# A change to a kernel

A Trainium2 kernel in Tile. Each change is traced through the code before it is run; then its result is given, and at the end why.

## The inputs

From the reference program:

~~~python
D_MODEL = 1024
BATCH = 1
SEQ = 256
DEPTH = 2
CHUNK = 64
N_MIXERS = 2
N_A_LAYERS = (DEPTH + 1) // 2
N_B_LAYERS = DEPTH // 2
N_VRES = max(N_B_LAYERS - 1, 0)
PLE_DIM = 256
D_FF = 2816
RMS_EPS = 1e-6
GMLP_BLOCK = 128
GMLP_WIDTH = 2 * D_MODEL
GMLP_GROUPS = 8
GMLP_GROUP_DIM = GMLP_WIDTH // GMLP_GROUPS
LN_EPS = 1e-5
RWKV_HEAD_DIM = 64
RWKV_HEADS = D_MODEL // RWKV_HEAD_DIM
DECAY_LORA = 64
AAA_LORA = 64
MV_LORA = 32
GATE_LORA = 160
GN_EPS = 64e-5
kernel_name = "hybrid_gmlp_rwkv7_macaron_trunk"
_drawn_inputs = setup_inputs
def setup_inputs(seed: int = 0) -> dict:
    key = jax.random.key(seed)
    ks = iter(jax.random.split(key, 40))
    f32 = jnp.float32
    def nrm(shape, scale):
        return jax.random.normal(next(ks), shape, f32) * scale
    def gain(shape):
        return 1.0 + nrm(shape, 0.05)
    D, E2, E = D_MODEL, 2 * GMLP_WIDTH, GMLP_WIDTH
    NA, NB = N_A_LAYERS, N_B_LAYERS
    return {
        "x": nrm((BATCH, SEQ, D), 1.0),
        "p": nrm((DEPTH, BATCH, SEQ, PLE_DIM), 1.0),
        "norm_g": gain((DEPTH, 8, D)),
        "ffn_w13": nrm((DEPTH, 2, D, 2 * D_FF), D ** -0.5),
        "ffn_w2": nrm((DEPTH, 2, D_FF, D), D_FF ** -0.5),
        "ple_w_gate": nrm((DEPTH, D, D), D ** -0.5),
        "ple_w_proj": nrm((DEPTH, PLE_DIM, D), PLE_DIM ** -0.5),
        "a_w_in": nrm((NA, D, E2), D ** -0.5),
        "a_b_in": nrm((NA, E2), 0.02),
        "a_v_gain": gain((NA, E)),
        "a_w_s": nrm((NA, GMLP_GROUPS, GMLP_BLOCK, GMLP_BLOCK), GMLP_BLOCK ** -0.5),
        "a_b_s": gain((NA, GMLP_GROUPS, GMLP_BLOCK)),
        "a_w_out": nrm((NA, E, D), E ** -0.5),
        "b_mu": jax.random.uniform(next(ks), (NB, 6, D), f32),
        "b_w_in": nrm((NB, 3, D, D), D ** -0.5),
        "b_w0": nrm((NB, D), 0.5),
        "b_w1": nrm((NB, D, DECAY_LORA), D ** -0.5),
        "b_w2": nrm((NB, DECAY_LORA, D), DECAY_LORA ** -0.5),
        "b_a0": nrm((NB, D), 0.1),
        "b_a1": nrm((NB, D, AAA_LORA), D ** -0.5),
        "b_a2": nrm((NB, AAA_LORA, D), AAA_LORA ** -0.5),
        "b_g1": nrm((NB, D, GATE_LORA), D ** -0.5),
        "b_g2": nrm((NB, GATE_LORA, D), GATE_LORA ** -0.5),
        "b_k_k": 0.85 + nrm((NB, D), 0.05),
        "b_k_a": gain((NB, D)),
        "b_r_k": nrm((NB, RWKV_HEADS, RWKV_HEAD_DIM), 0.1),
        "b_lnx": jnp.stack([gain((NB, D)), nrm((NB, D), 0.02)], axis=1),
        "b_w_out": nrm((NB, D, D), D ** -0.5),
        "b_v0": nrm((N_VRES, D), 0.1),
        "b_v1": nrm((N_VRES, D, MV_LORA), D ** -0.5),
        "b_v2": nrm((N_VRES, MV_LORA, D), MV_LORA ** -0.5),
    }
def setup_inputs(seed=0):
    import zlib
    import numpy as np
    out = dict(_drawn_inputs(seed))
    spreads = {}
    factors = {'a_b_in': 2.809, 'b_a0': 2.734, 'b_k_k': 8.0}
    for name, (base, spread) in spreads.items():
        noise = np.random.default_rng([zlib.crc32(name.encode()), seed]).standard_normal(out[name].shape)
        drawn = base * np.exp(spread * noise) if base else spread * noise
        out[name] = __import__('jax').numpy.asarray(drawn.astype(out[name].dtype))
    for name, factor in factors.items():
        out[name] = (out[name] * factor).astype(out[name].dtype)
    return out
~~~

## The kernel

This version passes the check below. Parts that the changes do not touch are left out, as marked.

~~~python
from collections import deque
from contextlib import ExitStack
import numpy as np
import concourse.bass as bass
import concourse.tile as tile
from concourse import mybir
F32 = mybir.dt.float32
F32R = mybir.dt.float32r
AF = mybir.ActivationFunctionType
ALU = mybir.AluOpType
AX = mybir.AxisListType
D = 1024
T = 256
NB = 2
KT = 8
DFF = 2816
FC = 11
H = 16
N = 64
NCH = 4
PLE = 256
DECAY = float(np.exp(-0.5))
CMID = 0.5 * DECAY
def _fit(fn, deg):
    n = deg + 1
    x = 0.5 + 0.5 * np.cos(np.pi * (np.arange(n) + 0.5) / n)
    return [float(c) for c in np.linalg.solve(np.vander(x, n, increasing=True), fn(x))]
CE = _fit(lambda q: np.cosh(CMID * np.sqrt(q)), 3)
CO = _fit(lambda q: np.sinh(CMID * np.sqrt(q)) / np.sqrt(q), 2)
SE, SO = CE[3] ** 0.5, CO[2] ** 0.5
BE, BO = CE[2] / (2 * SE), CO[1] / (2 * SO)
KE, KO = CE[1] - BE * BE, CO[0] - BO * BO
class Trunk:
    NSLOT = 20
    def __init__(self, ctx, tc, io):
# ... lines 36 to 39 left out
        ep = lambda name, bufs=1, **k: ctx.enter_context(tc.tile_pool(name=name, bufs=bufs, **k))
# ... lines 41 to 49 left out
        self.banks = deque(f"P{i}" for i in range(8))
# ... lines 51 to 58 left out
        self.lpool = 0
        self.rn = [None, None]
        self.pq = {}
    def slot(self, name, dt=F32):
        tag = self.free.popleft()
        self.uid += 1
        t = self.slots.tile([128, 2048], dt, name=f"{name}_{self.uid}", tag=tag)
        self.held[id(t)] = (tag, t)
        return t
    def drop(self, *ts):
        for t in ts:
            self.free.append(self.held.pop(id(t))[0])
    def bank(self, name):
        tag = self.banks.popleft()
        self.uid += 1
        t = self.pp.tile([128, 512], F32, name=f"{name}_{self.uid}", tag=tag)
        self.held[id(t)] = (tag, t)
        return t
    def unbank(self, *ts):
        for t in ts:
            self.banks.append(self.held.pop(id(t))[0])
    def small(self, cols, name, bufs=2, dt=F32):
        return self.sp.tile([128, cols], dt, name=name, tag=name, bufs=bufs)
    def emit_dma(self):
        i = self.n_dma
        src, p, n = self.units[i]
        t = self.rawp.tile([128, 1024], F32, name="raw", tag="raw")
        self.nc.sync.dma_start(t[:p, :n], src)
        self.raw[i] = t
        self.n_dma += 1
# ... lines 89 to 97 left out
        eng = self.nc.gpsimd if self.lpool and i % self.lpool == 0 else self.nc.vector
# ... lines 99 to 103 left out
    def pump(self, k, reserve=0, ahead=12):
        while k > 0 and self.n_split < len(self.units) and len(self.free) > reserve \
                and len(self.hl) < ahead:
            self.emit_split()
            k -= 1
    def need(self, i):
        while self.n_split <= i:
            self.emit_split()
        return self.hl[i][1], self.hl[i][2]
    def release(self, i):
        self.drop(self.hl.pop(i)[0])
    def mm3(self, out, lh, ll, rh, rl, start, stop):
        mm = self.nc.tensor.matmul
        mm(out, lhsT=lh, rhs=rh, start=start, stop=False)
        mm(out, lhsT=ll, rhs=rh, start=False, stop=False)
        mm(out, lhsT=lh, rhs=rl, start=False, stop=stop)
    def setup(self):
        nc, io = self.nc, self.io
        c = lambda cols, name, dt=F32: self.cp.tile([128, cols], dt, name=name, tag=name)
# ... lines 123 to 127 left out
        for b in range(NB):
            self.h[b] = hs[:, b * D:(b + 1) * D]
            for q in range(2):
                sl = slice(q * 512, (q + 1) * 512)
                nc.sync.dma_start(self.h[b][:, sl], io["x"][b * 128:(b + 1) * 128, sl])
                if b == 0 and q == 0:
                    nc.sync.dma_start(self.gT, io["gT"])
            if b == 0:
                while self.n_dma < min(4, len(self.units)):
                    self.emit_dma()
        self.mhalf = c(16, "mhalf")
        nc.vector.memset(self.mhalf, -0.5)
        self.ones = c(128, "ones")
        nc.vector.memset(self.ones, 1.0)
        nc.scalar.activation(self.small(1, "pre", 1), self.ones[:, 0:1], AF.Silu)
    def store(self, b, lo, hi):
        self.nc.sync.dma_start(self.io["out"][b * 128:(b + 1) * 128, lo:hi], self.h[b][:, lo:hi])
    def gain_tile(self, row):
        g = self.gp.tile([128, D], F32, name="gbc", tag="gbc")
        self.nc.sync.dma_start(g, row.partition_broadcast(128))
        return g
    def rsqrt_sum(self, name, a, eps, b=None):
        nc = self.nc
        r = self.small(1, name, 4)
        if b is None:
            nc.gpsimd.tensor_scalar(r, a, eps, None, op0=ALU.add)
        else:
            nc.gpsimd.tensor_scalar(r, a, b, eps, op0=ALU.add, op1=ALU.add)
        nc.gpsimd.tensor_tensor(r, r, self.mhalf[:, 0:1], op=ALU.pow)
        return r
    def sq_sum(self, src, scale, acc):
        n = src.shape[-1]
        j = self.sp.tile([128, 512], F32, name="junk", tag="junk", bufs=1)
        self.nc.scalar.activation(j[:, :n], src, AF.Square, scale=scale, accum_out=acc)
    def post_norm(self, b, halves, g, half_step):
        nc = self.nc
        f = 2.0 if half_step else 1.0
        ss = self.small(2, "ss", 4)
        for k in range(2):
            self.sq_sum(halves[k], f / 32.0, ss[:, k:k + 1])
        r = self.rsqrt_sum("rpost", ss[:, 0:1], f * f * 1e-6, ss[:, 1:2])
        for k in range(2):
            sl = slice(k * 512, (k + 1) * 512)
            tmp = self.small(512, "pn", 3)
            nc.vector.scalar_tensor_tensor(tmp, halves[k], r, g[:, sl], op0=ALU.mult, op1=ALU.mult)
            nc.vector.tensor_tensor(self.h[b][:, sl], self.h[b][:, sl], tmp, op=ALU.add)
        self.pre_norm(b)
    def pre_norm(self, b):
        if self.last:
            return
        ss = self.small(2, "ssp", 4)
        for k in range(2):
            self.sq_sum(self.h[b][:, k * 512:(k + 1) * 512], 1.0 / 32.0, ss[:, k:k + 1])
        self.rn[b] = self.rsqrt_sum("rpre", ss[:, 0:1], 1e-6, ss[:, 1:2])
    def transpose_split(self, src, dst, gcol=None, nkt=KT):
        nc = self.nc
        for k0 in range(0, nkt, 4):
            n = min(4, nkt - k0)
            ps = self.bank("tr")
            for k in range(n):
                nc.tensor.transpose(ps[:, k * 128:(k + 1) * 128], src[:, (k0 + k) * 128:(k0 + k + 1) * 128], self.ident)
            if gcol is None:
                v = ps[:, :n * 128].rearrange("p (k t) -> p k t", t=128)
                hi, lo = (d[:, k0:k0 + n, :] for d in dst)
                done = nc.scalar.copy(hi, v), nc.vector.tensor_tensor(lo, v, hi.bitcast(F32), op=ALU.subtract)
            else:
                for k in range(n):
                    v = ps[:, k * 128:(k + 1) * 128]
                    gc = self.gT[:, gcol * 8 + k0 + k:gcol * 8 + k0 + k + 1]
                    hi, lo = (d[:, k0 + k, :] for d in dst)
                    done = (nc.scalar.activation(hi, v, AF.Copy, scale=gc),
                            nc.vector.scalar_tensor_tensor(lo, v, gc, hi.bitcast(F32), op0=ALU.mult, op1=ALU.subtract))
            self.unbank(ps)
        return done
    def xslots(self):
        t = [self.slot("xT", F32R) for _ in range(2)]
        v = [q.rearrange("p (k t) -> p k t", t=T) for q in t]
        return t, [[q[:, :, b * 128:(b + 1) * 128] for q in v] for b in range(NB)]
    def ffn_units(self, f):
# ... lines 207 to 211 left out
        def put(d, c, l):
            d[c] = base + len(u)
            u.extend(l)
        put(at13, 0, w13(0))
        put(at13, 1, w13(1))
        for c in range(2, FC):
            put(at13, c, w13(c))
            put(at2, c - 2, w2(c - 2))
        put(at2, FC - 2, w2(FC - 2))
        put(at2, FC - 1, w2(FC - 1))
        self.units.extend(u)
        return at13, at2
    def ffn(self, l, j, at, filler=None):
# ... lines 225 to 229 left out
        acc = {}
        def start(b):
            if b == 0:
                q, v = self.xslots()
                xs.extend(q)
                xT.extend(v)
            self.transpose_split(self.h[b], xT[b], gcol)
            if self.rn[b] is None:
                self.pre_norm(b)
            rstd[b] = self.rn[b]
# ... lines 240 to 243 left out
        hv = lambda c: ring[c % 4 // 2][:, c % 2]
        xv = [q.rearrange("p (k t) -> p k t", t=T) for q in xs]
        hc_of = {}
        def A(c, b, mid=None):
            ps = self.bank("mm")
            for u in range(4):
                if u == 3 and mid:
                    mid(1)
                wh, wl = self.need(at13[c] + u)
                for q in range(2):
                    k = 2 * u + q
                    sl = slice(q * 512, (q + 1) * 512)
                    self.mm3(ps, xT[b][0][:, k, :], xT[b][1][:, k, :], wh[:, sl], wl[:, sl], k == 0, k == KT - 1)
                if b == 1:
                    self.release(at13[c] + u)
            sg = self.small(256, "k1", 6)
            hc = self.small(256, "k1", 6)
            nc.scalar.activation(sg, ps[:, :256], AF.Silu, scale=rstd[b])
            nc.vector.scalar_tensor_tensor(hc, ps[:, 256:], rstd[b], sg, op0=ALU.mult, op1=ALU.mult)
            self.unbank(ps)
            hc_of[c, b] = hc
        def TR(c, b):
            v = hv(c)[:, :, :, b * 128:(b + 1) * 128]
            self.transpose_split(hc_of.pop((c, b)), (v[:, 0], v[:, 1]), None, 2)
        def rows():
            ps = self.bank("rb")
            for b in range(NB):
                d = self.small(256, "k1", 6)
                nc.vector.tensor_scalar(d[:, :128], self.ident, rstd[b], None, op0=ALU.mult)
                nc.tensor.matmul(ps[:, b * 128:(b + 1) * 128], lhsT=self.ones, rhs=d[:, :128], start=True, stop=True)
            r = self.small(256, "yc", 4)
            nc.scalar.copy(r, ps[:, :T])
            self.unbank(ps)
            return r
        def AT(c):
            ps = [self.bank("mm") for _ in range(2)]
            for u in range(4):
                wh, wl = self.need(at13[c] + u)
                for q in range(2):
                    k = 2 * u + q
                    for j in range(2):
                        for i in range(2):
                            sl = slice(q * 512 + i * 256 + j * 128, q * 512 + i * 256 + j * 128 + 128)
                            self.mm3(ps[j][:, i * T:(i + 1) * T], wh[:, sl], wl[:, sl], xv[0][:, k, :], xv[1][:, k, :],
                                     k == 0 and i == 0, k == KT - 1 and i == 1)
                self.release(at13[c] + u)
                if u % 2:
                    self.pump(1, self.room)
            for j in range(2):
                z = self.small(512, "pn", 3)
                sg = self.small(256, "k1", 6)
                nc.vector.tensor_tensor(z.rearrange("p (i t) -> p i t", i=2), ps[j].rearrange("p (i t) -> p i t", i=2),
                                        rbc.unsqueeze(1).to_broadcast([128, 2, T]), op=ALU.mult)
                self.unbank(ps[j])
                nc.scalar.activation(sg, z[:, :T], AF.Silu)
                nc.vector.tensor_tensor(sg, sg, z[:, T:], op=ALU.mult)
                hi, lo = hv(c)[:, 0, j, :], hv(c)[:, 1, j, :]
                nc.scalar.copy(hi, sg)
                nc.vector.tensor_tensor(lo, sg, hi.bitcast(F32), op=ALU.subtract)
        def Dn(c, b):
            if b not in acc:
                acc[b] = [self.bank("acc") for _ in range(2)]
            v = hv(c)[:, :, :, b * 128:(b + 1) * 128]
            for k in range(2):
                wh, wl = self.need(at2[c] + k)
                for n in range(2):
                    sl = slice(n * 512, (n + 1) * 512)
                    self.mm3(acc[b][n], v[:, 0, k, :], v[:, 1, k, :], wh[:, sl], wl[:, sl],
                             c == 0 and k == 0, c == FC - 1 and k == 1)
                if b == 1:
                    self.release(at2[c] + k)
        P = lambda k: self.pump(k, self.room)
        A(0, 0); P(2); A(1, 0, start); P(1)
        g = self.gain_tile(self.io["norm_g"][l, 1 + 4 * j:2 + 4 * j, :])
        TR(0, 0)
        A(0, 1); P(2); TR(1, 0)
        rbc = rows()
        A(1, 1); P(2); TR(0, 1)
        for c in range(2, FC):
            AT(c); P(1)
            if c == 2:
                TR(1, 1)
            if c < FC - 1:
                Dn(c - 2, 0); P(2)
                Dn(c - 2, 1); P(1)
        self.drop(*xs)
        Dn(FC - 3, 0)
        Dn(FC - 2, 0)
        Dn(FC - 1, 0)
        self.post_norm(0, acc[0], g, True)
        self.unbank(*acc[0])
        P(2)
        Dn(FC - 3, 1)
        P(2)
        Dn(FC - 2, 1)
        P(2)
        nxt(0)
        Dn(FC - 1, 1)
        self.drop(*rs)
        if filler is not None:
            filler()
        self.post_norm(1, acc[1], g, True)
        self.unbank(*acc[1])
        yield
    def ple_units(self, l):
        io = self.io
        base = len(self.units)
        for k in range(2):
            self.units.append((io["wp"][l, k * 128:(k + 1) * 128, :], 128, D))
        at = len(self.units)
        for k in range(KT):
            self.units.append((io["wg"][l, k * 128:(k + 1) * 128, :], 128, D))
        return base, at
    def ple_load(self, l):
        nc = self.nc
        pT = self.slot("pT", F32R)
        pr = self.rawp.tile([128, 1024], F32, name="raw", tag="raw")[:, :512]
        nc.sync.dma_start(pr, self.io["pT"][l])
        nc.scalar.copy(pT[:, :512], pr)
        nc.vector.tensor_tensor(pT[:, 512:1024], pr, pT[:, :512].bitcast(F32), op=ALU.subtract)
        return pT
    def ple_proj(self, l, base):
        nc = self.nc
        pT = self.ple_load(l)
        v = pT[:, :1024].rearrange("p (s k t) -> p s k t", s=2, k=2)
        q = self.slot("pq")
        for b in range(NB):
            for n in range(2):
                sl = slice(n * 512, (n + 1) * 512)
                ps = self.bank("pp")
                for k in range(2):
                    wh, wl = self.need(base + k)
                    ts = slice(b * 128, (b + 1) * 128)
                    self.mm3(ps, v[:, 0, k, ts], v[:, 1, k, ts], wh[:, sl], wl[:, sl], k == 0, k == 1)
                nc.scalar.copy(q[:, b * D + n * 512:b * D + (n + 1) * 512], ps)
                self.unbank(ps)
        for k in range(2):
            self.release(base + k)
        self.drop(pT)
        self.pq[l] = q
    def ple(self, l, base):
        nc = self.nc
        xs, xT, rstd = [], [], [None, None]
        def start(b):
            if b == 0:
                q, v = self.xslots()
                xs.extend(q)
                xT.extend(v)
            rstd[b] = self.rn[b]
            self.transpose_split(self.h[b], xT[b], l * 8 + 6)
# ... lines 394 to 397 left out
        def G(b):
            ps = [self.bank("gate") for _ in range(2)]
            for k in range(KT):
                wh, wl = self.need(base + k)
                for n in range(2):
                    sl = slice(n * 512, (n + 1) * 512)
# ... lines 404 to 414 left out
        def E(b, ps):
            hv = []
            for n in range(2):
                gt = self.small(512, "pn", 3)
                nc.scalar.activation(gt, ps[n], AF.Sigmoid, scale=rstd[b])
                qv = q[:, b * D + n * 512:b * D + (n + 1) * 512]
                nc.vector.tensor_tensor(qv, qv, gt, op=ALU.mult)
                hv.append(qv)
            self.unbank(*ps)
            self.post_norm(b, hv, g, False)
# ... lines 425 to 469 left out
        order = [4, 5, 6, 7, 0, 1]
        at, out = {}, {}
        def put(d, c, l):
            d[c] = len(self.units)
            self.units.extend(l)
# ... lines 475 to 485 left out
    def gmlp(self, plan):
        nc, io = self.nc, self.io
        at, out = plan
        xs, xT, rstd = [], [], [None, None]
        def start(b):
            if b == 0:
                q, v = self.xslots()
                xs.extend(q)
                xT.extend(v)
            rstd[b] = self.rn[b]
            self.transpose_split(self.h[b], xT[b], 2)
# ... lines 497 to 507 left out
        bs = self.sp.tile([128, 8], F32, name="bsT", tag="bsT", bufs=1)
# ... lines 509 to 513 left out
        bias, ut, yT, acc = {}, {}, {}, {}
        vH, vL = [None, None], [None, None]
        def Z(c, b, dst, mid=None):
            if c not in bias:
                bias[c] = self.sp.tile([128, 512], F32, name="bin", tag="pn", bufs=3)
# ... lines 519 to 533 left out
        def V(c, b, mid=None):
            d = vn[b][:, (c - 4) * 512:(c - 3) * 512]
            Z(c, b, d, mid)
            nc.vector.bn_stats(stats[b][:, (c - 4) * 6:(c - 3) * 6], d)
        def LN(b, c):
# ... lines 539 to 545 left out
            if (c, "g") not in bias:
                bias[c, "g"] = self.sp.tile([128, 512], F32, name="vg", tag="pn", bufs=3)
# ... lines 548 to 553 left out
        def U(c, b):
            ut[c, b] = us[b][:, c * 512:(c + 1) * 512]
            Z(c, b, ut[c, b])
        def S(c, b):
            ps = self.bank("s")
            for q in range(2):
                gq = 2 * c + q
                sl = slice(gq * 256, (gq + 1) * 256)
                self.mm3(ps[:, q * 256:(q + 1) * 256], wsv[:, 0, gq, :], wsv[:, 1, gq, :], vH[b][:, sl], vL[b][:, sl], True, True)
            u = ut[c, b]
            for q in range(2):
                sl = slice(q * 256, (q + 1) * 256)
                nc.vector.scalar_tensor_tensor(u[:, sl], ps[:, sl], bs[:, 2 * c + q:2 * c + q + 1], u[:, sl], op0=ALU.add, op1=ALU.mult)
            self.unbank(ps)
        def TR(c, b):
            if c not in yT:
                yT[c] = self.slot("yT", F32R)
            v = yv(c, b)
            self.transpose_split(ut[c, b], (v[:, 0], v[:, 1]), None, 4)
        def yv(c, b):
            return yT[c][:, b * 1024:(b + 1) * 1024].rearrange("p (s k t) -> p s k t", s=2, t=128)
        def Dn(c, b):
            if b not in acc:
                acc[b] = [self.bank("acc") for _ in range(2)]
            v = yv(c, b)
            for k in range(4):
                wh, wl = self.need(out[c] + k)
                for n in range(2):
                    sl = slice(n * 512, (n + 1) * 512)
                    self.mm3(acc[b][n], v[:, 0, k, :], v[:, 1, k, :], wh[:, sl], wl[:, sl],
                             c == 0 and k == 0, c == 3 and k == 3)
                if b == 1:
                    self.release(out[c] + k)
                    self.pump(1)
                    if c == 3 and k == 1:
                        nxt(0)
            if b == 1:
                self.drop(yT.pop(c))
        P = self.pump
        V(4, 0); P(2); V(5, 0, start); P(1)
# ... lines 594 to 596 left out
        V(7, 0); P(2); V(7, 1); P(2)
        LN(0, 0); LN(1, 0)
        us.extend(self.slot("u") for _ in range(NB))
        U(0, 0); P(1); LN(0, 1); U(0, 1); P(1); LN(1, 1)
        U(1, 0); P(1); LN(0, 2); LN(1, 2); U(1, 1); P(1); LN(0, 3); LN(1, 3)
        self.drop(*vn)
        S(0, 0); S(0, 1)
        U(2, 0); P(2); TR(0, 0); U(2, 1); P(2); TR(0, 1)
        S(1, 0); S(1, 1)
        Dn(0, 0); P(2); Dn(0, 1)
        U(3, 0); P(2); TR(1, 0); U(3, 1); P(2); TR(1, 1)
        S(2, 0); S(2, 1)
        self.drop(*xs)
        Dn(1, 0); P(2); Dn(1, 1)
        TR(2, 0)
        S(3, 0); S(3, 1)
        Dn(2, 0)
        TR(3, 0)
        Dn(3, 0)
        TR(2, 1); TR(3, 1)
        self.drop(*vH, *vL, *us, ws)
        self.post_norm(0, acc[0], g, False)
        self.unbank(*acc[0])
        Dn(2, 1); P(2); Dn(3, 1)
        self.post_norm(1, acc[1], g, False)
        self.unbank(*acc[1])
        yield
    def rwkv_units(self):
        io = self.io
        at = {}
        def put(n, l):
            at[n] = len(self.units)
            self.units.extend(l)
        rows = lambda n: [(io["wrkv"][n, k * 128:(k + 1) * 128, :], 128, D) for k in range(KT)]
        put("k", rows(1))
        put("l1", [(io["w1a1"], 128, 1024)])
        put("l2", [(io["w2a2"], 128, 1024)])
        put("r", rows(0))
        put("v", rows(2))
        put("g1", [(io["g1"][q], 128, 640) for q in range(2)])
        put("g2", [(io["g2"][0:128, :], 128, D), (io["g2"][128:160, :], 32, D)])
        put("o", [(io["bwout"][k * 128:(k + 1) * 128, :], 128, D) for k in range(KT)])
        return at
    def rwkv(self, at):
        nc, io = self.nc, self.io
        mm = nc.tensor.matmul
        V, S, G = nc.vector, nc.scalar, nc.gpsimd
        cp, dp = self.rcp, self.rdp
        ct = lambda cols, name, dt=F32: cp.tile([128, cols], dt, name=name, tag=name)
        P = lambda k, res: self.pump(k, res)
        g8 = lambda t: t.rearrange("p (m t) -> p m t", t=T)
        EV, OD = slice(0, 64), slice(64, 128)
        half = (EV, OD)
        X = {}
        mu = lambda n, k: X["chT"][:, n * 8 + k:n * 8 + k + 1]
        vec = lambda n: X["chT"][:, 48 + n * 8:56 + n * 8]
        place = {1: 0, 3: 4, 4: 0, 0: 4, 2: 0, 5: 4}
        def xent(n, i):
            i += place[n]
            return X["xr"][i // 2][:, (i % 2) * 1024:(i % 2 + 1) * 1024].rearrange("p (s k t) -> p s k t", s=2, k=2)
        def xprod(n, pr, lo=0, hi=T, eng=None):
            tv = self.small(512, "pn", 3).rearrange("p (k t) -> p k t", k=2)[:, :, lo:hi]
            x = xent(n, pr)
            hv, dv = g8(X["hnT"]), g8(X["dxT"])
            for q in range(2):
                k = 2 * pr + q
                V.scalar_tensor_tensor(tv[:, q], dv[:, k, lo:hi], mu(n, k), hv[:, k, lo:hi], op0=ALU.mult, op1=ALU.add)
            S.copy(x[:, 0, :, lo:hi], tv)
            xlow()
            pend.append((eng or V, x[:, 1, :, lo:hi], tv, x[:, 0, :, lo:hi]))
        pend = []
        L = {}
        def behind(*names):
            c = ExitStack()
            for n in names:
                c.enter_context(self.tc.issue_after(L[n].ins))
            return c
        def xlow():
            while pend:
                eng, xl, tv, xh = pend.pop()
                i = eng.tensor_tensor(xl, tv, xh.bitcast(F32), op=ALU.subtract)
                if eng is V:
                    L["x"] = i
# ... lines 680 to 710 left out
        self.lpool = 2
        chT, hsel, mk, hnT, dxT, xr = (X[n] for n in ("chT", "hsel", "mk", "hnT", "dxT", "xr"))
        w0h = ct(16, "w0h")
# ... lines 714 to 747 left out
        def knorm(b, ps):
# ... lines 749 to 751 left out
            for q in range(2):
                V.tensor_tensor(kkn[:, q * 512:(q + 1) * 512], ps[q], kkbc[:, q * 512:(q + 1) * 512], op=ALU.mult)
                j = self.sp.tile([128, 512], F32, name="junk", tag="junk", bufs=1)
# ... lines 755 to 760 left out
        def kscale(b):
            k3 = kb[b][:, D:].rearrange("p (h t) -> p h t", t=64)
            G.tensor_tensor(k3, k3, ks[b].unsqueeze(2).to_broadcast([128, 16, 64]), op=ALU.mult)
        def ktr(b):
            for i, dst in enumerate((g8(kT), g8(kk))):
                for q in range(2):
                    ps = self.bank("tr")
                    for k in range(4):
                        o = i * D + (4 * q + k) * 128
                        nc.tensor.transpose(ps[:, k * 128:(k + 1) * 128], kb[b][:, o:o + 128], self.ident)
                    (S.copy if i or not b else V.tensor_copy)(dst[:, 4 * q:4 * q + 4, b * 128:(b + 1) * 128], ps.rearrange("p (k t) -> p k t", t=128))
                    self.unbank(ps)
            self.drop(kb[b])
# ... lines 774 to 779 left out
        kT, kk = self.slot("kT"), self.slot("kk")
# ... lines 781 to 783 left out
        wh, wl = self.need(at["l1"])
# ... lines 785 to 803 left out
        tw, av = self.slot("tw"), self.slot("a")
        wh, wl = self.need(at["l2"])
# ... lines 806 to 810 left out
        def low(j, g):
# ... lines 812 to 816 left out
            for q in range(2):
                m = 2 * g + q
                if j == 0:
                    S.activation(g8(tw)[:, m], ps[:, q * T:(q + 1) * T], AF.Tanh, bias=w0h[:, m:m + 1], scale=0.5)
                else:
                    S.activation(g8(av)[:, m], ps[:, q * T:(q + 1) * T], AF.Sigmoid, bias=vec(1)[:, m:m + 1])
            self.unbank(ps)
        q2, eo = self.slot("q2"), self.slot("eo")
        def scan(d, o):
            V.tensor_copy(hd(zt), hd(d))
            V.memset(hd(d), 0.0)
            V.tensor_tensor_scan(o, d, zt, 0.0, op0=ALU.mult, op1=ALU.add)
        def poly(i):
            sl = slice(i * 1024, (i + 1) * 1024)
            t, q, e, o = tw[:, sl], q2[:, sl], eo[:, :1024], eo[:, 1024:]
            return [
                lambda: S.activation(q, t, AF.Square),
                lambda: S.activation(e, q, AF.Square, scale=SE, bias=cb[:, 0:1]),
                lambda: S.activation(o, q, AF.Square, scale=SO, bias=cb[:, 1:2]),
                lambda: V.scalar_tensor_tensor(e, e, KE, q, op0=ALU.add, op1=ALU.mult),
                lambda: L.update(p=V.scalar_tensor_tensor(o, o, KO, t, op0=ALU.add, op1=ALU.mult)),
                lambda: V.scalar_tensor_tensor(q, e, CE[0], o, op0=ALU.add, op1=ALU.subtract),
                lambda: V.scalar_tensor_tensor(e, e, CE[0], o, op0=ALU.add, op1=ALU.add),
                lambda: scan(q, t),
                lambda: V.tensor_scalar(gC3[:, i * 16:(i + 1) * 16], c3(t)[:, :, N - 1:N], cm ** N, None, op0=ALU.mult),
                lambda: scan(e, q),
            ]
        def ab(i):
            sl = slice(i * 1024, (i + 1) * 1024)
            V.tensor_tensor(bt[:, sl], bt[:, sl], q2[:, sl], op=ALU.mult)
            ki, gi = c3(kk[:, sl]), c3(tw[:, sl])
            V.scalar_tensor_tensor(ki[:, :, 1:N], ki[:, :, 1:N], -1.0 / cm, gi[:, :, 0:N - 1], op0=ALU.mult, op1=ALU.mult)
            V.tensor_scalar(ki[:, :, 0:1], ki[:, :, 0:1], -1.0 / cm, None, op0=ALU.mult)
        steps = deque()
        def step(n):
            while n and steps:
                steps.popleft()()
                n -= 1
        for i in range(2):
            steps.extend(poly(i))
            steps.append(lambda i=i: ab(i))
        self.lpool = 0
        for g in range(4):
            low(0, g)
            xprod(0, g)
            if g == 0:
                knorm(1, p1)
            if g == 1:
                step(1)
        xlow()
        kscale(0)
        step(2)
        P(1, 2)
        ktr(0)
        for g in range(4):
            low(1, g)
            P(1, 2)
        step(4)
        kscale(1)
        ktr(1)
        self.release(at["l2"])
        bt = self.slot("bt")
        for i in range(4):
            sl = slice(i * 512, (i + 1) * 512)
            G.tensor_tensor(bt[:, sl], kk[:, sl], av[:, sl], op=ALU.mult)
        psr = [self.bank("r") for _ in range(4)]
        for k in range(KT):
            x = xent(0, k // 2)
            wh, wl = self.need(at["r"] + k)
            if k == 4:
                xr[:2] = [self.slot("xr", F32R) for _ in range(2)]
            for m in range(KT):
                ms = slice(m * 128, (m + 1) * 128)
                self.mm3(psr[m // 2][:, (m % 2) * T:(m % 2 + 1) * T], wh[:, ms], wl[:, ms], x[:, 0, k % 2, :], x[:, 1, k % 2, :],
                         k == 0 and m % 2 == 0, k == KT - 1 and m % 2 == 1)
            self.release(at["r"] + k)
            if k == 2:
                self.lpool = 2
            step(2)
            if k > 3:
                xprod(2, k - 4, eng=G)
            P(1, 3)
        xlow()
        step(99)
        self.drop(eo)
        gam, kt, ta = tw, q2, kk
        for m in range(KT):
            S.activation(g8(av)[:, m], g8(av)[:, m], AF.Identity, scale=vec(3)[:, m:m + 1], bias=w0h[:, 8 + m:9 + m])
        G.tensor_tensor(kT, kT, av, op=ALU.mult)
        self.drop(av)
        mx = self.slot("mx")
        blk = lambda t: t.rearrange("p (a b) -> p a b", b=32)
        md, mo = mx[:, :1024], mx[:, 1024:]
        for j in range(2):
            pd, po = self.bank("m"), self.bank("m")
            for i in range(16):
                p, c = 4 * j + i // 4, i % 4
                for h in range(2):
                    lo, hi = slice(0, 32), slice(32, 64)
                    b_, a_ = c4(bt)[half[h], p, c], c4(ta)[half[h], p, c]
                    for out, k, rs, cs in ((pd, 0, lo, lo), (pd, 32, hi, hi), (po, 0, lo, hi)):
                        o = h * 64 + k
                        mm(out[o:o + 32, i * 32:(i + 1) * 32], lhsT=b_[:, rs], rhs=a_[:, cs], start=True, stop=True)
            S.copy(md[:, j * 512:(j + 1) * 512], pd)
            for o in (0, 64):
                S.copy(mo[o:o + 32, j * 512:(j + 1) * 512], po[o:o + 32])
            self.unbank(pd, po)
        Wu, Mu, pr_ = blk(zt), blk(wu_[:, 1024:]), blk(md)
        V.memset(hd(zt), 0.0)
        V.memset(zt[:, 0:1024:33], 1.0)
        V.transpose(Mu, blk(md).rearrange("p n t -> p t n"))
        def sub(t0, t1):
            for t in range(t0, t1):
                V.tensor_tensor(pr_[:, :t, :t], Mu[:, t, 0:t].unsqueeze(1).to_broadcast([128, t, t]),
                                Wu[:, 0:t, 0:t].rearrange("p s i -> p i s"), op=ALU.mult)
                L["sub"] = V.tensor_reduce(Wu[:, t, 0:t], pr_[:, :t, :t], axis=AX.X, op=ALU.add)
        V.tensor_tensor(kt, kt, kT, op=ALU.mult)
        for q in range(4):
            xprod(5, q, eng=G)
        xlow()
        self.drop(hnT, dxT)
        gs = lambda t, g: t[:, g * 512:(g + 1) * 512].rearrange("p (m c t) -> p m c t", m=2, c=4)
        sk = [self.slot("sk") for _ in range(4)]
        skv = [t.rearrange("p (m h c t) -> p m h c t", m=2, h=2, c=4) for t in sk]
        for g in range(4):
            pv = psr[g].rearrange("p (m c t) -> p m c t", m=2, c=4)
            for h in range(2):
                S.copy(skv[g][half[h], :, h, :, 0:64], gs(ta, g)[half[h]])
                V.tensor_tensor(skv[g][half[h], :, h, :, 64:128], pv[half[h]], gs(gam, g)[half[h]], op=ALU.mult)
            V.tensor_tensor(kT[:, g * 512:(g + 1) * 512], kT[:, g * 512:(g + 1) * 512], psr[g], op=ALU.mult)
        self.unbank(*psr)
        self.drop(gam, ta)
        self.lpool = 1
        psv = [[self.bank("v") for _ in range(2)] for _ in range(NB)]
        rb_ = self.slot("rb")
        rbv = c4(rb_)
        late = []
        for k in range(KT):
            x = xent(2, k // 2)
            wh, wl = self.need(at["v"] + k)
            for b in range(NB):
                ts = slice(b * 128, (b + 1) * 128)
                for q in range(2):
                    sl = slice(q * 512, (q + 1) * 512)
                    self.mm3(psv[b][q], x[:, 0, k % 2, ts], x[:, 1, k % 2, ts], wh[:, sl], wl[:, sl], k == 0, k == KT - 1)
            self.release(at["v"] + k)
            sub(*((1, 9), (9, 12), (12, 15), (15, 17), (17, 19), (19, 21), (21, 23), (23, 24))[k])
            P(1, 2)
            g, m = k // 2, k % 2
            psb = self.bank("rb") if m == 0 else psb
            for h in range(2):
                hh, ho = half[h], half[1 - h]
                ps = self.bank("sc")
                pv = ps.rearrange("p (c t) -> p c t", c=4)
                for c in range(NCH):
                    mm(pv[ho, c], lhsT=c4(kt)[hh, k, c], rhs=skv[g][hh, m, h, c, :], start=True, stop=True)
                S.copy(skv[g][ho, m, h], pv[ho])
                a = skv[g][ho, m, h], skv[g][ho, m, h], mk[ho].unsqueeze(1).to_broadcast([64, 4, 128])
                if k > 5:
                    late.append(a)
                else:
                    G.tensor_tensor(*a, op=ALU.mult)
                self.unbank(ps)
            for c in range(NCH):
                for h in range(2):
                    hh = half[h]
                    mm(psb.rearrange("p (m c t) -> p m c t", m=2, c=4)[hh, m, c], lhsT=c4(bt)[hh, k, c], rhs=skv[g][hh, m, h, c, 64:128], start=True, stop=True)
            if m:
                S.copy(rb_[:, g * 512:(g + 1) * 512], psb)
# ... lines 986 to 988 left out
        sub(24, 32)
        self.drop(*xr[:2])
        vn = self.slot("vn")
        for b in range(NB):
# ... lines 993 to 998 left out
        for c in range(NCH):
            rs = half[c % 2]
            S.activation(svv[c // 2][OD, c % 2, :, 0, :], vv[rs, c // 2, :, 0, :], AF.Copy, scale=ck[rs, 0:1])
            S.activation(svv[c // 2][EV, c % 2, :, 1, :], vv[rs, c // 2, :, 1, :], AF.Copy, scale=ck[rs, 0:1])
        G.memset(svv[0][EV, 0, :, 0, :], 0.0)
        G.memset(svv[0][OD, 0, :, 1, :], 0.0)
# ... lines 1005 to 1066 left out
        def gains(b):
            gn = X["gn"]
            if b == 0:
                G8["la"] = self.gain_tile(io["lnx"][0:1, :])
            bs = slice(b * D, (b + 1) * D)
            G.tensor_tensor(vn[:, bs], vn[:, bs], gn[:, bs], op=ALU.mult)
            G.tensor_tensor(gn[:, bs], gn[:, bs], G8["la"], op=ALU.mult)
# ... lines 1074 to 1122 left out
        self.lpool = 0
# ... lines 1124 to 1128 left out
        gpost = self.gain_tile(io["norm_g"][1, 3:4, :])
# ... lines 1130 to 1211 left out
        def spread(c):
            v = norm[c, "v"] = self.small(8, "gv", 2)
            for q in range(2):
                j = self.small(256, "k1", 6)
                with behind("u"):
                    S.activation(j, norm[c, q], AF.Square, scale=0.125)
                V.tensor_reduce(v[:, 4 * q:4 * q + 4], r4(j), axis=AX.X, op=ALU.add)
            G.tensor_scalar(v, v, ck[:, 1:2], None, op0=ALU.add)
            G.tensor_tensor(v, v, self.mhalf[:, 0:8], op=ALU.pow)
        def scaled(c):
            v = norm.pop((c, "v"))
            with behind("c"):
                for q in range(2):
                    ms = slice(4 * q, 4 * q + 4)
                    yc = norm.pop((c, q))
                    vb = v[:, 4 * q:4 * q + 4].unsqueeze(2).to_broadcast([128, 4, 64])
                    for h in range(2):
                        L["z"] = V.tensor_tensor(yv[half[c % 2], c // 2, ms, h, :], r4(yc)[half[h]], vb[half[h]], op=ALU.mult)
        def tail(b):
            e = V if b else G
            for q in range(2):
                sl = slice(b * D + q * 512, b * D + (q + 1) * 512)
                e.tensor_tensor(yo[:, sl], yo[:, sl], X["gn"][:, sl], op=ALU.mult)
                L["g"] = e.tensor_tensor(yo[:, sl], yo[:, sl], vn[:, sl], op=ALU.add)
                if b:
                    otr(b, q)
        def otr(b, q):
            if q == 0:
                oT[b] = self.slot("oT", F32R)
            dst = oT[b].rearrange("p (s k t) -> p s k t", s=2, t=128)
            sl = slice(b * D + q * 512, b * D + (q + 1) * 512)
            L["ts"], L["tv"] = self.transpose_split(yo[:, sl], (dst[:, 0, 4 * q:4 * q + 4], dst[:, 1, 4 * q:4 * q + 4]), None, 4)
        def Dn(b):
            ps = [self.bank("o") for _ in range(2)]
            v = oT[b].rearrange("p (s k t) -> p s k t", s=2, t=128)
            for k in range(KT):
                wh, wl = self.need(at["o"] + k)
                for q in range(2):
                    sl = slice(q * 512, (q + 1) * 512)
                    self.mm3(ps[q], v[:, 0, k, :], v[:, 1, k, :], wh[:, sl], wl[:, sl], k == 0, k == KT - 1)
                if b:
                    self.release(at["o"] + k)
                    P(1, 0)
                    if k == 4:
                        nxt(0)
            return ps
        chunk(0)
        with behind("n"):
            P(1, 2)
        gate2(1)
        gains(1)
        chunk(1)
        with behind("n"):
            P(1, 2)
        chunk(2)
        self.drop(*bn)
        tail(0)
        with behind("n"):
            P(2, 2)
        chunk(3)
        spread(3)
        scaled(3)
        self.drop(*sk, *sv, xx, rb_)
        a0 = Dn(0)
        tail(1)
        with behind("ts", "tv"):
            P(2, 2)
            self.post_norm(0, a0, gpost, False)
        self.unbank(*a0)
        a1 = Dn(1)
        self.drop(*oT, yo, vn, X["gn"])
        self.post_norm(1, a1, gpost, False)
        self.unbank(*a1)
        yield
    def run(self, stages):
        names = [q[0] for q in stages]
        plan, gens = [], []
        for i, st in enumerate(stages):
            if st[0] == "ffn":
                plan.append(self.ffn_units(st[1] * 2 + st[2]))
            elif st[0] == "ple":
                plan.append(self.ple_units(st[1]))
            elif st[0] == "gmlp":
                plan.append(self.gmlp_units())
            else:
                plan.append(self.rwkv_units())
        for i, st in enumerate(stages):
            if st[0] == "ffn":
                fill = None
                if i + 1 < len(stages) and names[i + 1] == "ple":
                    fill = lambda l=st[1], a=plan[i + 1][0]: self.ple_proj(l, a)
                gens.append(self.ffn(st[1], st[2], plan[i], fill))
            elif st[0] == "ple":
                gens.append(self.ple(st[1], plan[i][1]))
            elif st[0] == "gmlp":
                gens.append(self.gmlp(plan[i]))
            else:
                gens.append(self.rwkv(plan[i]))
        self.setup()
        starts = [next(q) for q in gens] + [lambda b: None]
        for q in gens:
            next(q)
        if names[0] != "ffn":
            for b in range(NB):
                self.pre_norm(b)
        if names[0] == "ple":
            self.ple_proj(stages[0][1], plan[0][0])
        starts[0](0)
        for i, q in enumerate(gens):
            self.last = i + 1 == len(gens)
            self.room = 7 if not self.last and names[i + 1] == "rwkv" else 2
            q.send(starts[i + 1])
        for b in self.left:
            self.store(b, 0, D)
STAGES = [("ffn", 0, 0), ("gmlp",), ("ffn", 0, 1), ("ple", 0),
          ("ffn", 1, 0), ("rwkv",), ("ffn", 1, 1), ("ple", 1)]
def layout(inp):
# ... lines 1329 to 1335 left out
    a["gT"] = g.reshape(16, KT, 128).transpose(2, 0, 1).reshape(128, 128)
    w = f("ffn_w13").reshape(4, 4, 2, 128, 2, FC, 256)
    a["w13"] = w.transpose(0, 5, 1, 3, 2, 4, 6).reshape(4, FC, 4, 128, 1024)
    a["w2"] = f("ffn_w2").reshape(4, 2 * FC, 128, D)
    a["wp"] = f("ple_w_proj")
    a["wg"] = f("ple_w_gate")
# ... lines 1342 to 1355 left out
    a["mk"] = np.tile(np.concatenate([lt, le], 1), (2, 1))
    up = np.exp(CMID * np.arange(1, N + 1))
    a["ck"] = np.tile(np.stack([up, 64e-5 * up * up], 1), (2, 1)).astype(np.float32)
# ... lines 1359 to 1366 left out
def build(arrays, stages=None):
    stages = stages or STAGES
    import concourse.bacc as bacc
    nc = bacc.Bacc("TRN2", target_bir_lowering=False, num_devices=1)
    io = {k: nc.dram_tensor(f"in_{k}", v.shape, F32, kind="ExternalInput").ap() for k, v in arrays.items()}
    io["out"] = nc.dram_tensor("out_0_dram", (T, D), F32, kind="ExternalOutput").ap()
    with tile.TileContext(nc) as tc:
        with ExitStack() as ctx:
            Trunk(ctx, tc, io).run(stages)
    return nc
def kernel(**inputs):
    from concourse.bass_utils import run_bass_kernel_spmd as run
    arrays = layout(inputs)
    nc = build(arrays)
    r = run(nc, [{f"in_{k}": v for k, v in arrays.items()}], core_ids=[0])
    return r.results[0]["out_0_dram"].reshape(1, T, D)
~~~

## The check

Each version is built for the chip and then run in the instruction-level simulator with its race detector on. The run must end, and the outputs must be finite and agree with the reference within bounds. A version can fail by a data race, a semaphore race, a deadlock, NaN or inf, wrong values, a read of memory that it has not written, or a refusal by the build. The simulator fills memory that was never written with NaN and refuses most reads of bytes that still belong to an earlier tile. Tile gives a tile its slot at its first write; tiles of one tag take their slots in the order in which the code first writes them, while other ready work may be reordered; a deadlock over slots is found when the kernel is built. The race detector takes semaphore waits and drains, with what follows from them, as order. Queue order serves between TensorE's matmuls and transposes, except in the row-tile case below; on another engine it does not order a compute instruction's write after an earlier compute instruction's read, whatever the distance. It also counts as data races, when nothing orders them, two engines on one PSUM bank and 32-partition quadrant, reads included; two matmuls from different row tiles of one tiling mode into one bank and quadrant; and two Pool instructions in which different Q7 cores both read or both write the same 16 partitions, the cores being counted from each operand's start partition. A wait on an engine's compute instruction covers its earlier compute instructions. Most reads of SBUF or PSUM bytes last written under another tensor's name are refused, padding included.

## Change 1, to the kernel above

~~~diff
--- before.py
+++ after.py
@@ -159,18 +159,20 @@
         n = src.shape[-1]
         j = self.sp.tile([128, 512], F32, name="junk", tag="junk", bufs=1)
         self.nc.scalar.activation(j[:, :n], src, AF.Square, scale=scale, accum_out=acc)
-    def post_norm(self, b, halves, g, half_step):
+    def post_norm(self, b, halves, g, half_step, banks=()):
         nc = self.nc
         f = 2.0 if half_step else 1.0
         ss = self.small(2, "ss", 4)
+        mg = []
         for k in range(2):
             self.sq_sum(halves[k], f / 32.0, ss[:, k:k + 1])
+            mg.append(self.small(512, "pn", 3))
+            nc.vector.tensor_tensor(mg[k], halves[k], g[:, k * 512:(k + 1) * 512], op=ALU.mult)
+        self.unbank(*banks)
         r = self.rsqrt_sum("rpost", ss[:, 0:1], f * f * 1e-6, ss[:, 1:2])
         for k in range(2):
-            sl = slice(k * 512, (k + 1) * 512)
-            tmp = self.small(512, "pn", 3)
-            nc.vector.scalar_tensor_tensor(tmp, halves[k], r, g[:, sl], op0=ALU.mult, op1=ALU.mult)
-            nc.vector.tensor_tensor(self.h[b][:, sl], self.h[b][:, sl], tmp, op=ALU.add)
+            hv = self.h[b][:, k * 512:(k + 1) * 512]
+            nc.vector.scalar_tensor_tensor(hv, mg[k], r, hv, op0=ALU.mult, op1=ALU.add)
         self.pre_norm(b)
     def pre_norm(self, b):
         if self.last:
@@ -304,13 +306,16 @@
             if b not in acc:
                 acc[b] = [self.bank("acc") for _ in range(2)]
             v = hv(c)[:, :, :, b * 128:(b + 1) * 128]
-            for k in range(2):
+            order = [(k, n) for k in range(2) for n in range(2)]
+            if c == FC - 1:
+                order.sort(key=lambda q: q[1])
+            for k, n in order:
                 wh, wl = self.need(at2[c] + k)
-                for n in range(2):
-                    sl = slice(n * 512, (n + 1) * 512)
-                    self.mm3(acc[b][n], v[:, 0, k, :], v[:, 1, k, :], wh[:, sl], wl[:, sl],
-                             c == 0 and k == 0, c == FC - 1 and k == 1)
-                if b == 1:
+                sl = slice(n * 512, (n + 1) * 512)
+                self.mm3(acc[b][n], v[:, 0, k, :], v[:, 1, k, :], wh[:, sl], wl[:, sl],
+                         c == 0 and k == 0, c == FC - 1 and k == 1)
+            if b == 1:
+                for k in range(2):
                     self.release(at2[c] + k)
         P = lambda k: self.pump(k, self.room)
         A(0, 0); P(2); A(1, 0, start); P(1)
@@ -330,8 +335,7 @@
         Dn(FC - 3, 0)
         Dn(FC - 2, 0)
         Dn(FC - 1, 0)
-        self.post_norm(0, acc[0], g, True)
-        self.unbank(*acc[0])
+        self.post_norm(0, acc[0], g, True, acc[0])
         P(2)
         Dn(FC - 3, 1)
         P(2)
@@ -342,8 +346,7 @@
         self.drop(*rs)
         if filler is not None:
             filler()
-        self.post_norm(1, acc[1], g, True)
-        self.unbank(*acc[1])
+        self.post_norm(1, acc[1], g, True, acc[1])
         yield
     def ple_units(self, l):
         io = self.io
@@ -615,11 +618,9 @@
         Dn(3, 0)
         TR(2, 1); TR(3, 1)
         self.drop(*vH, *vL, *us, ws)
-        self.post_norm(0, acc[0], g, False)
-        self.unbank(*acc[0])
+        self.post_norm(0, acc[0], g, False, acc[0])
         Dn(2, 1); P(2); Dn(3, 1)
-        self.post_norm(1, acc[1], g, False)
-        self.unbank(*acc[1])
+        self.post_norm(1, acc[1], g, False, acc[1])
         yield
     def rwkv_units(self):
         io = self.io
@@ -873,41 +874,13 @@
             P(1, 2)
         step(4)
         kscale(1)
-        ktr(1)
         self.release(at["l2"])
         bt = self.slot("bt")
-        for i in range(4):
-            sl = slice(i * 512, (i + 1) * 512)
-            G.tensor_tensor(bt[:, sl], kk[:, sl], av[:, sl], op=ALU.mult)
-        psr = [self.bank("r") for _ in range(4)]
-        for k in range(KT):
-            x = xent(0, k // 2)
-            wh, wl = self.need(at["r"] + k)
-            if k == 4:
-                xr[:2] = [self.slot("xr", F32R) for _ in range(2)]
-            for m in range(KT):
-                ms = slice(m * 128, (m + 1) * 128)
-                self.mm3(psr[m // 2][:, (m % 2) * T:(m % 2 + 1) * T], wh[:, ms], wl[:, ms], x[:, 0, k % 2, :], x[:, 1, k % 2, :],
-                         k == 0 and m % 2 == 0, k == KT - 1 and m % 2 == 1)
-            self.release(at["r"] + k)
-            if k == 2:
-                self.lpool = 2
-            step(2)
-            if k > 3:
-                xprod(2, k - 4, eng=G)
-            P(1, 3)
-        xlow()
-        step(99)
-        self.drop(eo)
         gam, kt, ta = tw, q2, kk
-        for m in range(KT):
-            S.activation(g8(av)[:, m], g8(av)[:, m], AF.Identity, scale=vec(3)[:, m:m + 1], bias=w0h[:, 8 + m:9 + m])
-        G.tensor_tensor(kT, kT, av, op=ALU.mult)
-        self.drop(av)
         mx = self.slot("mx")
         blk = lambda t: t.rearrange("p (a b) -> p a b", b=32)
         md, mo = mx[:, :1024], mx[:, 1024:]
-        for j in range(2):
+        def triangle(j):
             pd, po = self.bank("m"), self.bank("m")
             for i in range(16):
                 p, c = 4 * j + i // 4, i % 4
@@ -921,6 +894,38 @@
             for o in (0, 64):
                 S.copy(mo[o:o + 32, j * 512:(j + 1) * 512], po[o:o + 32])
             self.unbank(pd, po)
+        psr = [self.bank("r") for _ in range(4)]
+        for k in range(KT):
+            x = xent(0, k // 2)
+            wh, wl = self.need(at["r"] + k)
+            if k == 4:
+                xr[:2] = [self.slot("xr", F32R) for _ in range(2)]
+            for m in range(KT):
+                ms = slice(m * 128, (m + 1) * 128)
+                self.mm3(psr[m // 2][:, (m % 2) * T:(m % 2 + 1) * T], wh[:, ms], wl[:, ms], x[:, 0, k % 2, :], x[:, 1, k % 2, :],
+                         k == 0 and m % 2 == 0, k == KT - 1 and m % 2 == 1)
+            self.release(at["r"] + k)
+            if k == 0:
+                ktr(1)
+                for i in range(4):
+                    sl = slice(i * 512, (i + 1) * 512)
+                    G.tensor_tensor(bt[:, sl], kk[:, sl], av[:, sl], op=ALU.mult)
+            if k == 2:
+                self.lpool = 2
+            step(2)
+            if k == 6:
+                triangle(0)
+            if k > 3:
+                xprod(2, k - 4, eng=G)
+            P(1, 6 if k > 4 else 3)
+        xlow()
+        step(99)
+        self.drop(eo)
+        triangle(1)
+        for m in range(KT):
+            S.activation(g8(av)[:, m], g8(av)[:, m], AF.Identity, scale=vec(3)[:, m:m + 1], bias=w0h[:, 8 + m:9 + m])
+        G.tensor_tensor(kT, kT, av, op=ALU.mult)
+        self.drop(av)
         Wu, Mu, pr_ = blk(zt), blk(wu_[:, 1024:]), blk(md)
         V.memset(hd(zt), 0.0)
         V.memset(zt[:, 0:1024:33], 1.0)
@@ -931,10 +936,6 @@
                                 Wu[:, 0:t, 0:t].rearrange("p s i -> p i s"), op=ALU.mult)
                 L["sub"] = V.tensor_reduce(Wu[:, t, 0:t], pr_[:, :t, :t], axis=AX.X, op=ALU.add)
         V.tensor_tensor(kt, kt, kT, op=ALU.mult)
-        for q in range(4):
-            xprod(5, q, eng=G)
-        xlow()
-        self.drop(hnT, dxT)
         gs = lambda t, g: t[:, g * 512:(g + 1) * 512].rearrange("p (m c t) -> p m c t", m=2, c=4)
         sk = [self.slot("sk") for _ in range(4)]
         skv = [t.rearrange("p (m h c t) -> p m h c t", m=2, h=2, c=4) for t in sk]
@@ -946,7 +947,10 @@
             V.tensor_tensor(kT[:, g * 512:(g + 1) * 512], kT[:, g * 512:(g + 1) * 512], psr[g], op=ALU.mult)
         self.unbank(*psr)
         self.drop(gam, ta)
-        self.lpool = 1
+        for q in range(4):
+            xprod(5, q, eng=G)
+        xlow()
+        self.drop(hnT, dxT)
         psv = [[self.bank("v") for _ in range(2)] for _ in range(NB)]
         rb_ = self.slot("rb")
         rbv = c4(rb_)
@@ -1276,12 +1280,10 @@
         tail(1)
         with behind("ts", "tv"):
             P(2, 2)
-            self.post_norm(0, a0, gpost, False)
-        self.unbank(*a0)
+            self.post_norm(0, a0, gpost, False, a0)
         a1 = Dn(1)
         self.drop(*oT, yo, vn, X["gn"])
-        self.post_norm(1, a1, gpost, False)
-        self.unbank(*a1)
+        self.post_norm(1, a1, gpost, False, a1)
         yield
     def run(self, stages):
         names = [q[0] for q in stages]
~~~

### Trace

1. The hunks, in diff order.
 - `post_norm`: new `banks`; two `pn` tiles `mg[k] = halves[k]*g`; `unbank(*banks)` before `rsqrt_sum`; one in-place `scalar_tensor_tensor` per half on `self.h[b]`.
 - ffn `Dn`: for `c == FC - 1` the order is sorted by `n`; the releases follow the loop.
 - Callers in ffn, gmlp and rwkv: the accumulators are passed as `banks`.
 - rwkv: `ktr(1)` and the `bt` product move to after r unit 0; `mx` is taken before the r loop; `triangle(0)` runs at k=6, `triangle(1)` after `step(99)`; the reserve is 6 for k>4.
 - rwkv: `xprod(5, q)` and `drop(hnT, dxT)` move behind the `sk` fill and `drop(gam, ta)`; `lpool = 1` goes.

2. `post_norm` arithmetic. With f=2, `sq_sum` scales by 2/32, so ss is 4·mean(x²) and eps is 4e-6; r is 0.5/rms. Old: h + x·r·g. New: `scalar_tensor_tensor(hv, mg[k], r, hv, op0=mult, op1=add)` gives (x·g)·r + h. This differs only in fp32 rounding. f=1 is the same.

3. Operands. `mg[k]` takes one PSUM input and one SBUF input (`g`); the Trainium skill on PSUM allows VectorE one tensor input from PSUM. The second op reads SBUF tensors, both starting at partition 0, with a `[128,1]` fp32 scalar. The output covers exactly the same elements as `hv`, so there is no partial overlap of the kind that spoils a two-port mode; two tensor inputs exclude that mode anyway. In `ple`'s `E`, `halves` are SBUF views and `banks=()` unbanks nothing.

4. Are two `pn` tiles live at once too many? `pn` has `bufs=3`. Order of first writes: mg[0], mg[1]. Both are last read by the final loop, which needs r, which needs only the `sq_sum` results. No third `pn` tile is asked for between. In `E`, the two `gt` tiles are finished once multiplied into `qv`. In ffn the last `z` of `AT(10)` is read before `Dn(10,·)`. The `pn` tiles of gmlp (`bin`, `vg`) and of `xprod` end before their post norms. `nxt(0)` runs before `post_norm(1)`, and its rwkv body is left out, so that tile use is not judged. No cycle shows in the print.

5. Can the early `unbank` hand a bank out while still read? The reads of `halves[k]` are `sq_sum` and the `mg` product, both written above `self.unbank(*banks)`; the final loop reads only `mg`. The next tile of that tag waits for those accesses. Nothing between the old and new unbank places takes a bank, so the deque order is unchanged too. ACT and DVE reads of one bank are serialised by Tile.

6. ffn `Dn(10, b)`: order (0,0),(1,0),(0,1),(1,1). `start` is `c == 0 and k == 0`, false here; `stop` falls on k=1 for each n. For c=0 the order is unsorted: k=0, n=0 and 1 carry start, each on its own bank. Releases: at b=1 both units were already split by the b=0 call, so `need` pops nothing, and late release costs nothing. For c=10, both weights are held until the loop's end.

7. The rwkv step queue. `poly` gives 10 entries and `ab` one, so 22 in all. Before the loop: step(1)+step(2)+step(4) = 7, indices 0 to 6. In the r loop: k=0 takes 7,8; k=1 takes 9,10; k=2: 11,12; k=3: 13,14; k=4: 15,16; k=5: 17,18; k=6: 19,20; k=7: 21. `ab(0)` is index 10 and `ab(1)` is 21. Does `ab(0)` meet `bt` and `kk` before they are written? `ktr(1)` and the four `G.tensor_tensor(bt...)` are issued at k=0, above `step(2)`; index 10 comes at k=1. Indices 0 to 9 touch tw, q2, eo, zt and gC3, not bt or kk. Closed.

8. `triangle(0)` at k=6, after `step(2)`. Pairs p = 0..3, columns 0:1024 of `bt` and `ta = kk`; `ab(0)` finished them at k=1. `triangle(1)`: p = 4..7, after `step(99)`, so `ab(1)` is behind it. `gam, kt, ta = tw, q2, kk` now only names tiles earlier. `md`, `mo` are each written for 512 columns per j, and `V.transpose(Mu, ...)` reads `md` after both. `po` is read only at 0:32 and 64:96, exactly the partitions the matmuls write. `triangle` does not touch `zt`, which `scan` still uses at k=6. In `triangle`, h=0 contracts partitions 0:64 into 0:64, h=1 64:128 into 64:128: different row tiles, different quadrants.

9. Banks in the loop. `psr` 4, plus `tr` one at a time in `ktr(1)`, plus `pd`, `po` at k=6: a peak of 6 of 8. `knorm` is partly left out; the former code held 4+2 in the same phase.

10. Slots: can `popleft` find `free` empty? Tiles shown held at the loop: hnT, dxT, two xr, kT, kk, tw, av, q2, eo, kb[1], bt, mx: 13, with `wu_` perhaps 14. `P(1, 2)` pumps only above 2 free, so the tight case is 2 free. Releasing l2 gives 3, bt 2, mx 1. Then 20-14-1 = 5 weight slots: r0 to r4.
 - k=0: release 2, `ktr(1)` drops kb[1]: 3; no pump.
 - k=1: release 4, pump r5: 3. k=2: r6, 3. k=3: r7, 3.
 - k=4: the two `xr` take it to 1, release 2. k=5: 3; k=6: 4; k=7: 5. Reserve 6 stops pumping.
 
 After: eo 6, av 7; sk takes 4: 3; gam and ta 5; hnT and dxT 7; rb_ 6. With two more tiles held elsewhere, r0 to r2 are ready: k=1..3 pump r3 to r5, k=4 ends at 2, and `need` at k=6,7 pops from 3 each time; sk then finds 5. Never empty.

11. Step 10 leaves the question of slot waits. `mx` is first written at k=6, by copies depending on `ab(0)` and the banks; its tag's former holder was dropped in earlier code. r0's matmuls need weights, `xent(0)` and the `psr` banks, not kb[1], so putting `ktr(1)` after them closes no cycle.

12. `av`: `bt = kk*av` at k=0 precedes the in-place Identity, which still follows the loop. `kT` is filled by `ktr(1)` and then multiplied by `av`; fine.

13. `xprod(5, q)`: it writes `place[5] = 4`, that is xr[2:], last read by the r matmuls of entry 0. It reads hnT, dxT, now dropped after it and its `xlow()`. `sk` is taken while they are still held, so no alias. `gam` and `ta` are read by the `sk` fill before `drop(gam, ta)`. `xlow` clears `pend`, so a delayed subtract cannot reach a dropped tile. `lpool` stays 2 instead of 1: `eng` alternates GpSimd and VectorE, both used before.

14. rwkv's `post_norm(0)` within `behind("ts","tv")`: it puts ACT and DVE instructions behind the `tail(1)` transposes, which do not depend on it; `a0` was issued earlier. No ring of waits.

15. Weighing. No fault follows from the printed lines. The riskiest new access is `triangle(0)` reading the first halves of `bt` and `kk` within the r loop, closed by `ab(0)` at index 10, k=1; next is the slot count at k=4, closed by reserve 3. Left-out lines (rwkv `start`, `knorm`, `gate1`) bear the remaining doubt. The forecast is a pass.

Verdict before the run: it passes the check (chance of passing: 85 in 100).

### Result

The version passed the check.

## Why change 1 passed

A near version read memory that it had not written, or went out of bounds:

~~~text
RuntimeError: Attempt to read data for sbuf tensor kk_476_7477 (id: 900) accessed memory that's potentially conflicting with
  - w_448_7107 (line 65, 
~~~

From that version to this one:

~~~diff
--- before.py
+++ after.py
@@ -906,11 +906,12 @@
                          k == 0 and m % 2 == 0, k == KT - 1 and m % 2 == 1)
             self.release(at["r"] + k)
-            step(2)
-            if k == 1:
-                self.lpool = 1
+            if k == 0:
                 ktr(1)
                 for i in range(4):
                     sl = slice(i * 512, (i + 1) * 512)
                     G.tensor_tensor(bt[:, sl], kk[:, sl], av[:, sl], op=ALU.mult)
+            if k == 2:
+                self.lpool = 2
+            step(2)
             if k == 6:
                 triangle(0)
~~~

The exposed place is `step(2)` in the r loop, which runs a queue with no regard to `ktr(1)`. Before the loop, `step(1)`, `step(2)` and `step(4)` remove 7 entries. `poly(0)` has 10, so `ab(0)` is index 10 and is popped at k=1, after 7 and 8 at k=0. `ab(0)` reads `bt[:, sl]` and `kk[:, sl]` over 1024 columns, four blocks of both batches. `ktr(0)` fills only batch 0 of `kk`; `ktr(1)` fills batch 1, and the four `G.tensor_tensor(bt...)` fill `bt`. Here both stand under `if k == 0:`, above `step(2)`, so those writes precede `ab(0)` in program order and Tile makes the reads wait.

In the near version `step(2)` came first and `ktr(1)` stood under `if k == 1`. Index 10 was then issued before batch 1 of `kk` existed. The message fits: a read of `kk_476_7477` met bytes still belonging to `w_448_7107`, an earlier tile. The instruction is likely the `kk` update in `ab(0)`; the message does not name it. `bt` was equally unwritten there. The deciding rule, refusal of bytes last written under another tensor's name, comes from the check and the message. In the kernel before the change, `ktr(1)` and the `bt` loop stood ahead of the whole r loop.

On a chip. No chip run of this version is shown, and a pass in the simulator leaves that open.

The trace in hindsight. Step 7 decided it: it counted the queue, put `ab(0)` at index 10 in k=1, and found `ktr(1)` and the `bt` products issued at k=0 above `step(2)`. The near run failed at exactly that place. Recounted: 7 entries gone before the loop, 22 in all, the last one at k=7. The slot tally in step 10 also adds up on its assumptions. Step 10 assumed how many tiles are held elsewhere, and steps 4 and 9 rested in part on left-out lines. The pass settles the slot-deadlock doubt of steps 4, 10 and 11 for the build.

To carry over. When a producer is moved into a loop that also drains a deferred work queue, count the queue entries to the first consumer and check that the producer is issued before that pop, for every column range the consumer reads.
